# A change to a kernel

A Trainium2 kernel in raw Bass. Each change is traced through the code before it is run; then its result is given, and at the end why.

## The inputs

From the reference program:

~~~python
D_MODEL = 1024
BATCH = 1
SEQ = 256
DEPTH = 2
N_MIXERS = 2
N_META = 16
GRID_W = 64
NA_KH = 8
NA_KW = 16
NA_HEADS = 16
NA_HEAD_DIM = D_MODEL // NA_HEADS
DA_HEADS = 8
DA_HEAD_DIM = D_MODEL // (2 * DA_HEADS)
T5_BUCKETS = 32
T5_MAX_DIST = 128
Q_BLOCK = 128
D_FF = int(math.ceil(8 * D_MODEL / 3 / 128)) * 128
FFN_RES = 0.5
RMS_EPS = 1e-6
N_A_LAYERS = (DEPTH + 1) // 2
N_B_LAYERS = DEPTH // 2
DEPTH_2 = 1
MIX_WIDTH = D_MODEL
ATT_HEADS = 8
ATT_HEAD_DIM = 64
ATT_W = ATT_HEADS * ATT_HEAD_DIM
ROPE_DIM = ATT_HEAD_DIM // 4
ROPE_THETA = 500000.0
MOBA_BLOCK = 256
MOBA_TOPK = 3
Q_BLOCK_2 = 64
MLSTM_HEADS = 4
MLSTM_QK_DIM = 64
MLSTM_V_DIM = 128
ML_QK_W = MLSTM_HEADS * MLSTM_QK_DIM
ML_V_W = MLSTM_HEADS * MLSTM_V_DIM
MLSTM_CHUNK = 64
D_FF_2 = 4 * D_MODEL
EPS = 1e-6
IN_SPLITS = (ATT_W, ATT_W, ATT_W, ML_QK_W, ML_QK_W, ML_V_W, ML_V_W, MLSTM_HEADS, MLSTM_HEADS)
IN_WIDTH = 3 * ATT_W + 2 * ML_QK_W + 2 * ML_V_W + 2 * MLSTM_HEADS
_drawn_inputs = setup_inputs
def setup_inputs(seed=0):
    out = dict(first_inputs(seed))
    for name, value in second_inputs(seed + 1).items():
        if name != "x":
            out[name + "_2"] = value
    return out
def setup_inputs(seed=0):
    import zlib
    import numpy as np
    out = dict(_drawn_inputs(seed))
    spreads = {}
    factors = {'da_subln_g': 3.53,
     'g_mix_pre_2': 3.539,
     'b_igate_2': 64.0,
     'g_mlstm_out_2': 74.02,
     'g_mix_post_2': 16.738,
     'g_mlp_pre_2': 54.027,
     'g_mlp_post_2': 80.216}
    for name, (base, spread) in spreads.items():
        noise = np.random.default_rng([zlib.crc32(name.encode()), seed]).standard_normal(out[name].shape)
        drawn = base * np.exp(spread * noise) if base else spread * noise
        out[name] = __import__('jax').numpy.asarray(drawn.astype(out[name].dtype))
    for name, factor in factors.items():
        out[name] = (out[name] * factor).astype(out[name].dtype)
    return out
~~~

## The kernel

This version passes the check below. Parts that the changes do not touch are left out, as marked.

~~~python
import math
from contextlib import ExitStack
import numpy as np
import concourse.bass as bass
from concourse import mybir
ALU = mybir.AluOpType
ACT = mybir.ActivationFunctionType
AX_X = mybir.AxisListType.X
F32 = mybir.dt.float32
F32R = mybir.dt.float32r
I32 = mybir.dt.int32
P = 128
D = 1024
DC = D // P
NX = 256
NM = 16
NT = NX + NM
# ... lines 18 to 20 left out
EPS = 1e-6
# ... lines 22 to 35 left out
G_NA_BQKV = 96
G_NA_BO = 120
# ... lines 38 to 49 left out
NA, DA, MIX, MLP = 1, 4, 6, 7
SHARED_OUT = (DA,)
# ... lines 52 to 80 left out
def parts_of(phase_index):
# ... lines 82 to 84 left out
    if second and k not in (NA, DA, MIX):
# ... lines 86 to 93 left out
def program(nc, A, out):
    with ExitStack() as ctx:
        def sem(name):
            return ctx.enter_context(nc.semaphore(name))
        start = (nc.sbuf_base + 63) // 64 * 64
        cursor = [start]
        def sb(name, shape, dt=F32, at=None):
            cur = cursor if at is None else at
            t = nc.alloc_sbuf_tensor_at(name, shape, dt, offset=cur[0])
            cur[0] += (4 * int(np.prod(shape[1:])) + 63) // 64 * 64
            return t
# ... lines 105 to 117 left out
        sq = sb("sq", [P, 2, 2, NT])
        sq_sum = sb("sq_sum", [P, 2, NT])
        rstd = sb("rstd", [P, 2, NT])
        sd = sb("sd", [P, NT])
# ... lines 122 to 125 left out
        eps = sb("eps", [P, 2])
        warm = sb("warm", [P, 2])
        row_sums = sb("row_sums", [P, 32])
        row_recip = sb("row_recip", [P, 32])
        neg_max = sb("neg_max", [P, 32])
        meta_stat = sb("meta_stat", [NM, 3, 16])
        lam_in = sb("lam_in", [P, 4, 64])
# ... lines 133 to 138 stand in the diff
        assert end <= nc.sbuf_usable_end, (end, nc.sbuf_usable_end)
        c = [region]
        hid_hi = sb("hid_hi", [P, FC, NT], F32R, c)
        hid_lo = sb("hid_lo", [P, FC, NT], F32R, c)
# ... lines 143 to 146 left out
        x_rows = sb("x_rows", [P, 2, D], F32, c)
        meta_rows = sb("meta_rows", [NM, D], F32, c)
# ... lines 149 to 165 left out
        out_rows = sb("out_rows", [P, 2, D], F32, c)
        scaled_rows = sb("scaled_rows", [P, 2, D], F32, c)
        assert c[0] <= end
        c = [y_at]
        gain_wide = sb("gain_wide", [P, D], F32, c)
        assert c[0] <= z_at
        c = [sq_at]
        squares = sb("squares", [P, 512], F32, c)
# ... lines 174 to 185 left out
        v_rows = sb("v_rows", [P, 2, D], F32, c)
        v_meta = sb("v_meta", [NM, D], F32, c)
        o_meta = sb("o_meta", [NM, D], F32, c)
# ... lines 189 to 193 left out
        o_rows = sb("o_rows", [P, 2, D], F32, c)
# ... lines 195 to 199 left out
        turned = sb("turned", [P, 2, 3 * P], F32, c)
# ... lines 201 to 237 left out
        acc = ctx.enter_context(nc.psum_tensor("acc", [P, 2, 2, 512], F32))
        aux = ctx.enter_context(nc.psum_tensor("aux", [P, 4, 512], F32))
        acc_flat = acc[:, :, :, :].rearrange("p a b n -> p (a b) n")
# ... lines 241 to 298 left out
        row_rstd = sem("row_rstd")
        out_full = sem("out_full")
        mixers = {}
        for k, tag in ((NA, "na"), (DA, "da"), (MIX, "mix")):
# ... lines 303 to 309 stand in the diff
        meta_exp = sem("meta_exp")
        meta_turn = sem("meta_turn")
        meta_copied = sem("meta_copied")
        meta_pv = sem("meta_pv")
# ... lines 314 to 333 left out
        ml_mm = sem("ml_mm")
        ml_logw = sem("ml_logw")
        ml_exp = sem("ml_exp")
# ... lines 337 to 342 stand in the diff
        ml_gated = sem("ml_gated")
        def rows(w):
            return w.rearrange("(k p) n -> p k n", p=P)
        def source(phase_index, i, j):
            k, second = divmod(phase_index, 2)
            k0, nk = parts_of(phase_index)[j]
            if k in (NA, DA, MIX):
                first = {NA: A["na_w_qkv"][0], DA: A["da_w_qkv"][0], MIX: A["w_in_2"][0]}[k]
                last = {NA: A["na_w_o"][0], DA: A["da_w_o"][0], MIX: A["w_out_2"][0]}[k]
# ... lines 352 to 363 left out
        def attention_units(k):
            units = []
            if k == NA:
                for u in range(32):
                        t, hd = u // 2 % 2, u // 4 * 2 + u % 2
                        q = slice(64 * (hd % 2), 64 * (hd % 2) + 64)
                        o = acc_flat[:, 2 * t + hd // 8, 64 * (hd % 8):64 * (hd % 8) + 64]
                        units.append((proj[q, hd // 2, P * t:P * t + P], proj[q, 8 + hd // 2, 0:NT], NT,
                                      na_bias[:, hd, t, ::-1], 64 * hd, 64, 2, True, o))
            else:
                for hd in range(8):
                    for t in range(2):
                        q = slice(64 * (hd % 2), 64 * (hd % 2) + 64)
                        w = P * (t + 1)
                        o = acc_flat[:, 2 + t, 64 * hd:64 * hd + 64]
# ... lines 379 to 400 left out
        def wait(eng, s, value):
            if isinstance(value, int) and value <= 0:
                return
            eng.wait_ge(s, value)
        block = ctx.enter_context(nc.Block())
        @block.sync
        def _(sp):
            def load(phase_index, i, j):
# ... lines 409 to 412 left out
                wait(sp, panel_used, p - 3)
# ... lines 414 to 438 left out
            def value_blocks_in():
                sp.wait_ge(blocks_zeroed, 1)
                sp.wait_ge(mixers[NA]["vm_copied"], 1)
# ... lines 442 to 506 left out
        def _(pe):
# ... lines 508 to 731 left out
            def keep_warm(bank, count):
                for _ in range(count):
                    nc.tensor.matmul(bank[:, 0:P], ones[:, :], ones[:, :], start=True, stop=True)
            def turn_values(k, b):
# ... lines 736 to 756 left out
                if b == 3 and k != MIX:
# ... lines 758 to 761 left out
                    tr.then_inc(s["vm_turned"], 1)
# ... lines 763 to 782 left out
            def mix_attention():
# ... lines 784 to 786 left out
                side, rows_ = acc_flat[:, 0, :], acc_flat[:, 1, :]
                for step in range(n + 3):
                    if step < n:
                        q, kk, w, bias, v0, vw, nb, rest, o = units[step]
                        if step in (0, 8, 12):
                            pe.wait_ge(rope_done, {0: 4, 8: 6, 12: 8}[step])
                        wait(pe, s["logits"], step - 1)
                        if step % 3 == 1 or step > 11:
                            keep_warm(aux[:, step % 2, 3 * P:], 2)
                        nc.tensor.matmul(aux[:, step % 2, 0:w], q, kk, start=True, stop=True).then_inc(s["scores"], 1)
                    if step in (0, 3, 6, 9):
# ... lines 798 to 800 left out
                        wait(pe, ml_w, hd)
# ... lines 802 to 807 left out
                        wait(pe, ml_copied, hd)
# ... lines 809 to 815 left out
                    if step == 1:
                        pe.wait_ge(s["v_copied_act"], 2)
                    if step in (1, 2):
                        keep_warm(aux[:, 3, :], 4)
                    if step == 2:
                        pe.wait_ge(cols_copied, 2)
                    if step > n:
                        keep_warm(aux[:, 0, :], 3)
                    if 2 <= step <= n + 1:
                        u = step - 2
                        nb = units[u][6]
                        pe.wait_ge(s["probs"], u + 1)
                        wait(pe, s["turned_copied"], u - 1)
                        for b in range(nb):
                            tr = nc.tensor.transpose(aux[:, 2 + u % 2, P * b:P * b + P], probs[:, u % 3, P * b:P * b + P],
                                                     ident[:, :])
                        tr.then_inc(s["turned"], 1)
                    if step >= 3:
                        u = step - 3
# ... lines 835 to 845 stand in the diff
                        nc.tensor.matmul(rows_[:, 0:P + 1], wt[:, hd % 2, 0:P], v_ml[:, 0, hd, 0:P + 1],
                                         start=True, stop=True)
                        nc.tensor.matmul(rows_[:, NX:NX + P + 1], wt[:, hd % 2, P:NX], v_ml[:, 0, hd, 0:P + 1],
                                         start=True, stop=False)
                        nc.tensor.matmul(rows_[:, NX:NX + P + 1], wt[:, hd % 2, NX:3 * P], v_ml[:, 1, hd, 0:P + 1],
                                         start=False, stop=True).then_inc(ml_pv, 1)
            def mix_turn(c):
# ... lines 853 to 860 stand in the diff
                for t in range(2):
                    tr = nc.tensor.transpose(aux[:, c % 4, P * t:P * t + P], o_rows[:, t, P * c:P * c + P], ident[:, :])
                tr.then_inc(s["o_turned"], 1)
            def from_mix_heads():
                n = 2 * MIX + 1
# ... lines 866 to 873 stand in the diff
                        mix_turn(1)
                    if q == 3:
                        mix_turn(2)
                        mix_turn(3)
# ... lines 878 to 889 left out
            def na_early_scores(q):
                s = mixers[NA]
                if q == 2:
                    pe.wait_ge(s["vm_copied"], 1)
# ... lines 894 to 898 left out
            def da_scores(step):
                for u in (2 * step, 2 * step + 1):
                    q, kk, bias = da_unit(u)
                    nc.tensor.matmul(aux[:, u % 2, 0:NT], q, kk, start=True, stop=True).then_inc(mixers[DA]["scores"], 1)
            def da_early_scores(q):
                s = mixers[DA]
                if q == 2:
                    pe.wait_ge(s["vm_copied"], 1)
                    pe.wait_ge(acc_free, PHASES[2 * DA].a0 + 9)
# ... lines 908 to 911 left out
            def na_attention(between):
# ... lines 913 to 919 left out
                def blocks_add(g):
                    pe.wait_ge(keys_copied, g + 1)
                    pe.wait_ge(blocks_full, 16 * 16)
                    for t in range(2):
                        mm = nc.tensor.matmul(acc_flat[:, 2 * t + g, :], turned_meta[:, t, :], v_blocks[:, g, :],
                                              start=False, stop=True)
                    mm.then_inc(blocks_added, 1)
                for step in range(16 + 3):
# ... lines 928 to 940 left out
                    if 1 <= step <= 16:
                        pair = step - 1
                        wait(pe, s["turned_copied"], pair - 1)
# ... lines 944 to 949 left out
                        tr.then_inc(s["turned"], 1)
# ... lines 951 to 954 left out
                    if 2 <= step <= 17:
                        pair = step - 2
                        pe.wait_ge(s["turned_copied"], pair + 1)
# ... lines 958 to 963 left out
                        mm.then_inc(s["pv"], 1)
# ... lines 965 to 969 left out
            def da_attention():
                s = mixers[DA]
                for step in range(16 + 3):
                    if step == 3:
                        pe.wait_ge(acc_free, PHASES[2 * DA].a0 + 12)
# ... lines 975 to 1099 left out
        def _(act):
            def high(n, i, j, piece=0, pieces=1):
# ... lines 1102 to 1110 left out
                ins = nc.scalar.activation(w_hi[:, slot, w], raw[:, slot, w], ACT.Copy)
                if piece == pieces - 1:
                    ins.then_inc(w_hi_ready, 1)
            def square(event, pair, src, tokens, bias=None):
# ... lines 1115 to 1121 left out
                if bias is None:
                    nc.scalar.activation(dst, src, ACT.Square).then_inc(sq_ready, 1)
                else:
                    nc.scalar.activation(dst[:, 0, :], src[:, 0, :], ACT.Square, bias=bias[0])
                    nc.scalar.activation(dst[:, 1, :], src[:, 1, :], ACT.Square, bias=bias[1]).then_inc(sq_ready, 1)
            def square_half(k, m):
# ... lines 1128 to 1134 left out
                bias = gains[:, G_NA_BO + 6 + m:G_NA_BO + 7 + m] if k == NA else 0.0
                nc.scalar.activation(sq[:, 1, m, 0:tokens], acc[:, 1, m, 0:tokens], ACT.Square, bias=bias).then_inc(sq_ready, 1)
            loads = [0]
            def load_table(func):
                wait(act, table_loaded, loads[0])
                nc.scalar.activation(warm[:, 1:2], warm[:, 0:1], func).then_inc(table_loaded, 1)
                loads[0] += 1
            def deviation(k, tokens):
# ... lines 1143 to 1146 left out
                if k < MLP:
                    nc.scalar.activation(floor[:, 0:tokens], ps_post[:, 0:tokens], ACT.Identity, bias=eps[:, 1:2],
                                         scale=EPS / D).then_inc(floor_ready, 1)
            def deviation_in(k, tokens):
# ... lines 1151 to 1154 left out
                else:
                    act.wait_ge(variance_ready, k)
                    nc.scalar.activation(floor[:, 0:tokens], floor[:, 0:tokens], ACT.Sqrt).then_inc(sd_ready, 1)
            def high_part(k, c):
                g0, _, _, tokens, _ = SUBS[k]
                act.wait_ge(h_ready, DC * k + c + 1)
                nc.scalar.activation(x_hi[:, c, 0:tokens], h[:, c, 0:tokens], ACT.Copy,
                                     scale=gains[:, g0 + c:g0 + c + 1]).then_inc(x_hi_ready, 1)
# ... lines 1163 to 1171 left out
            def boundary(k):
# ... lines 1173 to 1184 left out
                if k + 1 not in (NA, DA, MIX, MLP):
                    load_table(ACT.Silu)
            def bodies(n, step):
                ph = PHASES[n]
                total = ph.panels // 4
                loop_to = total if n % 2 == 0 and n // 2 not in (NA, DA, MIX) else 1
# ... lines 1191 to 1201 left out
            def output_steps(n, k):
# ... lines 1203 to 1205 left out
                def step(i, j):
                    local = 4 * i + j
                    if local == 1:
                        load_table(ACT.Sqrt)
                    if (local + 1) % groups_of == 0 and local < last and k < MLP:
                        g = local // groups_of
                        act.wait_ge(panel_used, PHASES[n].p0 + local + 1)
                        bias = [gains[:, b:b + 1] for b in range(G_NA_BO + 2 * g, G_NA_BO + 2 * g + 2)] if k == NA else None
                        square(2 * k + 1, g, banks(n, 0, g)[:, :, 0:tokens] if k in SHARED_OUT else acc[:, g % 2, :, 0:tokens], tokens, bias)
                    if local <= last - 2 and (k not in SHARED_OUT or local > 0):
                        high(n, i, j + 2)
                    if local == last - 2 and k < MLP:
                        high(n, i, j + 3)
                        if k not in (NA, DA, MIX):
                            high(n, i, j + 4)
                    if local == last - 1 and k in (NA, DA, MIX):
                        high(n, i, j + 3)
                    if local == last and k < MLP:
                        boundary(k)
                bodies(n, step)
            def mix_attention():
# ... lines 1227 to 1233 stand in the diff
                        act.wait_ge(s["turned"], v + 1)
                        wait(act, s["pv"], v - 1)
                        nc.scalar.activation(turned[:, v % 2, 0:nb * P], aux[:, 2 + v % 2, 0:nb * P], ACT.Copy)\
                            .then_inc(s["turned_copied"], 1)
                    if u < n:
                        w = units[u][2]
                        act.wait_ge(s["logits"], u + 1)
                        wait(act, s["turned"], u - 2)
                        nc.scalar.activation(probs[:, u % 3, 0:w], logits[:, u % 2, 0:w], ACT.Exp, scale=-1.0,
                                             bias=neg_max[:, u:u + 1], accum_out=row_sums[:, u:u + 1])\
                            .then_inc(s["probs"], 1)
                    if u in (0, 3, 6, 9):
# ... lines 1246 to 1248 left out
                        nc.scalar.activation(ex[:, hd % 2, 0:NX], ex[:, hd % 2, 0:NX], ACT.Exp,
                                             bias=r_col[:, 0, hd:hd + 1])
                        nc.scalar.activation(ex[:, hd % 2, NX:3 * P], ex[:, hd % 2, NX:3 * P], ACT.Exp,
                                             bias=r_col[:, 1, hd:hd + 1]).then_inc(ml_exp, 1)
                    if u in (2, 5, 8, 11):
                        hd = u // 3
# ... lines 1255 to 1262 stand in the diff
                    between(u)
                    if u == 4:
                        act.wait_ge(panel_used, PHASES[2 * NA].p0 + 12)
                    na_exp(u)
            def na_exp(u):
                    s = mixers[NA]
                    act.wait_ge(s["logits"], u + 1)
                    wait(act, s["turned"], u // 2 - 7)
                    wait(act, meta_gathered, u - 15)
                    nc.scalar.activation(na_prob(u), logits[:, u % 2, :], ACT.Exp, scale=-1.0,
                                         bias=neg_max[:, u:u + 1], accum_out=row_sums[:, u:u + 1]).then_inc(s["probs"], 1)
            def da_exp(step):
                s = mixers[DA]
                for u in (2 * step, 2 * step + 1):
                    act.wait_ge(s["logits"], u + 1)
                    if u % 2 == 0:
                        wait(act, s["mixed"], step - 1)
                    nc.scalar.activation(da_probs[:, u % 4, :], logits[:, u % 2, :], ACT.Exp, scale=-1.0,
                                         bias=neg_max[:, u:u + 1], accum_out=row_sums[:, u:u + 1])\
                        .then_inc(s["probs"], 1)
            def da_attention():
                s = mixers[DA]
                def evict(idx):
                    t, hd = divmod(idx, 8)
                    act.wait_ge(s["pv"], idx + 1)
                    wait(act, s["stats"], idx - 7)
                    squares = sq[:, :, :, :].rearrange("p a b n -> p (a b n)")
                    scale = row_recip[:, 2 * idx:2 * idx + 1]
                    nc.scalar.activation(squares[:, P * (idx % 8):P * (idx % 8) + P], acc_flat[:, idx % 4, 0:P],
                                         ACT.Square, scale=scale, accum_out=stat[:, 0, idx:idx + 1]).then_inc(s["stats"], 1)
                    nc.scalar.activation(o_rows[:, t, P * hd:P * hd + P], acc_flat[:, idx % 4, 0:P], ACT.Copy,
                                         scale=scale).then_inc(s["evicted"], 1)
                for step in range(16 + 4):
                    if 2 <= step < 16:
                        da_exp(step)
                    if 2 <= step < 18:
                        idx = step - 2
                        act.wait_ge(s["turned_copied"], idx + 1)
                        wait(act, s["pv"], idx - 1)
                        nc.scalar.activation(da_turned[0:NM, idx % 2, 2 * P:3 * P], aux[0:NM, 2 + idx % 2, 2 * P:3 * P],
                                             ACT.Copy).then_inc(s["turned_rest"], 1)
                    if step == 18:
                        load_table(ACT.Sqrt)
                    if step >= 4:
                        evict(step - 4)
                act.wait_ge(s["stats"], 16)
            def values(k, b):
# ... lines 1310 to 1315 left out
                nc.scalar.activation(dst, src, ACT.Copy).then_inc(s["v_copied_act"], 1)
                if b == 3 and k != MIX:
                    act.wait_ge(s["vm_turned"], 1)
                    nc.scalar.activation(v_meta[:, :].rearrange("p (a n) -> p a n", a=2), aux[0:NM, 0:2, :],
                                         ACT.Copy).then_inc(s["vm_copied"], 1)
            def mix_part(i, j):
# ... lines 1322 to 1331 left out
                if (i, j) == (2, 1):
                    act.wait_ge(gate_step, 5)
                    nc.scalar.activation(gate[3][:, :], gate[2][:, :], ACT.Exp, scale=-1.0).then_inc(gate_act, 1)
                    act.wait_ge(gate_act, 1)
                    nc.scalar.activation(gate[2][:, :], gate[3][:, :], ACT.Ln, bias=ones[0:4, 0:1]).then_inc(gate_act, 1)
                if (i, j) == (2, 3):
                    act.wait_ge(gate_step, 11)
                    nc.scalar.activation(gate[10][:, :], gate[9][:, :], ACT.Exp, scale=-1.0).then_inc(gate_act, 1)
# ... lines 1340 to 1352 left out
            def first_high(p):
                act.wait_ge(raw_full[p], 16)
                nc.scalar.activation(w_hi[:, p, :], raw[:, p, :], ACT.Copy).then_inc(w_hi_ready, 1)
# ... lines 1356 to 1373 left out
            for k in range(8):
# ... lines 1375 to 1377 left out
                if k in (NA, DA, MIX):
                    s = mixers[k]
                    def step(i, j):
# ... lines 1381 to 1393 left out
                        if (i, j) == (2, 3) and k == DA:
                            da_exp(0)
                            da_exp(1)
                        if k == NA:
                            a = i * 4 + (ph.a0 + j)
                            act.wait_ge(acc_free, a + 1)
                            for m in range(2):
                                col = (2 - i) * 8 + 2 * j + m
                                ins = nc.scalar.activation(
                                    proj[:, col, :], z[:, j % 2, 0, m, :], ACT.Identity,
                                    bias=gains[:, G_NA_BQKV + col:G_NA_BQKV + col + 1])
                            ins.then_inc(s["proj"], 1)
                    bodies(n, step)
                    if k == NA:
# ... lines 1408 to 1413 left out
                        for c in range(8):
                            act.wait_ge(s["o_turned"], c + 1)
                            nc.scalar.activation(x_hi[:, c, :], aux[:, c % 4, 0:NT], ACT.Copy).then_inc(x_hi_ready, 1)
                        act.wait_ge(lam_step, 2)
                        nc.scalar.activation(lam[:, 2:4], lam[:, 0:2], ACT.Exp).then_inc(lam_exp, 1)
                    if k == DA:
                        da_attention()
                        nc.scalar.activation(stat[:, 1, :], stat[:, 0, :], ACT.Sqrt, bias=eps[:, 0:1],
                                             scale=1.0 / P).then_inc(s["sd"], 1)
                        for c in range(8):
                            act.wait_ge(s["o_turned"], c + 1)
                            nc.scalar.activation(x_hi[:, c, 0:NX], aux[:, c % 4, 0:NX], ACT.Copy,
# ... lines 1426 to 1434 stand in the diff
                                src = aux[:, c, 0:NX]
                            else:
                                act.wait_ge(ml_gated, q + 1)
                                src = gated[:, c % 2, :]
                            nc.scalar.activation(x_hi[:, c, 0:NX], src, ACT.Copy).then_inc(x_hi_ready, 1)
                    if k in SHARED_OUT:
                        high(n + 1, 0, 2)
                elif k == MLP:
                    def step(i, j):
# ... lines 1444 to 1446 left out
                        nc.scalar.activation(mlp_hi[:, bass.ds(i * 8 + 2 * j, 2), :], z[:, j % 2, 1, :, 0:NX], ACT.Copy)\
                            .then_inc(hid_hi_ready, 1)
                    bodies(n, step)
                else:
                    before = ffns.index(k) * FC // 2
                    def step(i, j):
# ... lines 1453 to 1458 left out
                        else:
                            act.wait_ge(hidf_ready, unit + 1)
                            nc.scalar.activation(hid_hi[:, bass.ds(i * 4 + (j // 2) * 2, 2), 0:tokens],
                                                 z[:, u, 1, :, 0:tokens], ACT.Copy).then_inc(hid_hi_ready, 1)
                    bodies(n, step)
                output_steps(n + 1, k)
            for t in range(2):
                for b in range(2):
                    q = 2 * t + b
                    act.wait_ge(quarter_done, q + 1)
                    wait(act, quarter_square, q)
                    nc.scalar.activation(squares[:, :], aux[:, q, :], ACT.Square, accum_out=stat[:, 0, q:q + 1])\
# ... lines 1471 to 1473 left out
                nc.scalar.activation(stat[:, 2, t:t + 1], stat[:, 0, 2 * t + 1:2 * t + 2], ACT.Sqrt,
                                     bias=stat[:, 1, t:t + 1], scale=1.0 / D).then_inc(row_sd, 1)
        @block.vector
        def _(dve):
# ... lines 1478 to 1487 left out
            def reciprocal(k, tokens):
                dve.wait_ge(sd_ready, 2 * k + 1)
                nc.vector.reciprocal(rstd[:, 0, 0:tokens], floor[:, 0:tokens]).then_inc(rstd_ready, 1)
                dve.wait_ge(rstd_ready, max(2 * k, 1))
# ... lines 1492 to 1497 left out
            def add_squares(event, pair, tokens):
                dve.wait_ge(sq_ready, squares_before(event) + pair + 1)
                wait(dve, sq_added, additions(event) + pair - 1)
                nc.vector.tensor_tensor(sq_sum[:, :, 0:tokens], sq_sum[:, :, 0:tokens], sq[:, pair % 2, :, 0:tokens],
                                        ALU.add).then_inc(sq_added, 1)
# ... lines 1503 to 1517 left out
            def residual(k):
                tokens = SUBS[k][4]
                for m in range(2):
                    dve.wait_ge(sq_ready, squares_before(2 * k + 1) + 4 + m)
                    ins = scaled_y(k, 6 + m, acc[:, 1, m, 0:tokens], tokens)
                ins.then_inc(acc_free, 1)
# ... lines 1524 to 1552 left out
            def unscale_h(k, part):
                tokens = SUBS[k][3]
                if part == 0:
                    nc.vector.reciprocal(rstd[:, 1, 0:tokens], sd[:, 0:tokens]).then_inc(rstd_ready, 1)
# ... lines 1557 to 1586 left out
            def evacuate(n, i, j, tokens, dst, p, factor=None):
# ... lines 1588 to 1594 left out
                if factor is None:
                    ins = nc.vector.tensor_tensor(dst, src, spread(0, tokens), ALU.mult)
                else:
                    ins = nc.vector.scalar_tensor_tensor(out=dst, in0=src, scalar=factor, in1=spread(0, tokens),
                                                         op0=ALU.mult, op1=ALU.mult)
                ins.then_inc(acc_free, 1)
            def bodies(n, step):
                ph = PHASES[n]
                total = ph.panels // 4
                loop_to = total if n % 2 == 0 and n // 2 not in (NA, DA, MIX) else 1
# ... lines 1605 to 1617 left out
            def output_steps(n, k):
# ... lines 1619 to 1622 left out
                def step(i, j):
                    local = 4 * i + j
                    if (local + 1) % groups_of == 0 and local < last and k < MLP:
                        g = local // groups_of
                        dve.wait_ge(sq_ready, squares_before(2 * k + 1) + g + 1)
                        for m in range(2):
                            ins = scaled_y(k, 2 * g + m, (banks(n, 0, g) if k in SHARED_OUT else acc[:, g % 2, :, :])[:, m, 0:tokens], tokens)
                        ins.then_inc(acc_free, 1)
                    if local <= last - 2 and (k not in SHARED_OUT or local > 0):
                        low(n, i, j + 2)
                    if local == last - 2 and k < MLP:
                        low(n, i, j + 3)
                        if k not in (NA, DA, MIX):
                            low(n, i, j + 4)
                    if local == last - 1 and k in (NA, DA, MIX):
# ... lines 1638 to 1640 left out
                    if k > 0 and k not in (NA, DA, MIX) and 4 <= local < 9:
# ... lines 1642 to 1645 left out
            def mask_bias(g):
                dve.wait_ge(bias_full[g], 16 * 16)
                dve.wait_ge(mask_full, 16 * 3)
                for hd in range(4 * g, 4 * g + 4):
                    b = na_bias[:, hd, :, NM:NT].rearrange("p t (y x) -> p t y x", y=4)
                    nc.vector.tensor_tensor(b, b, na_mask[:, :].unsqueeze(1).unsqueeze(1).broadcast_to([P, 2, 4, GRID_W]),
                                            ALU.add).then_inc(masked, 2)
# ... lines 1653 to 1656 left out
                                      aux[:, b, :].rearrange("p (c t n) -> p c t n", c=2, t=2))\
                    .then_inc(s["v_copied"], 1)
            def mix_attention():
                s = mixers[MIX]
# ... lines 1661 to 1669 stand in the diff
                        dve.wait_ge(s["scores"], u + 1)
                        wait(dve, s["probs"], u - 1)
                        nc.vector.tensor_tensor_reduce(
                            out=logits[:, u % 2, 0:w], in0=aux[:, u % 2, 0:w], in1=bias, scale=-1.0,
                            scalar=3e38, op0=ALU.add, op1=ALU.min, accum_out=neg_max[:, u:u + 1])\
                            .then_inc(s["logits"], 1)
                    if u in (0, 3, 6, 9):
                        hd = u // 3
                        dve.wait_ge(ml_mm, hd + 1)
                        nc.vector.tensor_tensor(ex[:, hd % 2, 0:NX], rows_[:, 0:NX], causal_t[:, :], ALU.add)
                        nc.vector.tensor_tensor(ex[:, hd % 2, NX:3 * P], rows_[:, P:NX], causal_t[:, 0:P], ALU.add)\
# ... lines 1681 to 1683 left out
                    if u in (1, 4, 7, 10):
                        hd = u // 3
                        dve.wait_ge(ml_exp, hd + 1)
                        wait(dve, ml_pv, hd - 1)
# ... lines 1688 to 1696 left out
                    if u == 12:
                        dve.wait_ge(ml_copied, 4)
                        nc.vector.tensor_copy(den, ml_num[:, :, :, P:P + 1].rearrange("p h t n -> p h (t n)"))\
                            .then_inc(ml_norm, 1)
                        dve.wait_ge(ml_norm, 1)
                        nc.vector.scalar_tensor_tensor(out=den2, in0=den, scalar=-1.0, in1=den, op0=ALU.mult,
# ... lines 1703 to 1743 stand in the diff
                size = FULL * CW // 2
                w = slice(half * size, half * size + size)
                dve.wait_ge(w_hi_ready, PHASES[n].p0 + local + 1)
                ins = nc.vector.tensor_tensor(w_lo[:, slot, w], raw[:, slot, w], w_hi[:, slot, w].bitcast(F32), ALU.subtract)
                if half:
                    ins.then_inc(w_lo_ready, 1)
# ... lines 1750 to 1762 left out
            def na_logits(u):
                s = mixers[NA]
                dve.wait_ge(s["scores"], u + 1)
                wait(dve, s["probs"], u - 1)
                nc.vector.tensor_tensor_reduce(
                    out=logits[:, u % 2, :], in0=aux[:, u % 2, 0:NT], in1=attention_units(NA)[u][3], scale=-1.0,
                    scalar=3e38, op0=ALU.add, op1=ALU.min, accum_out=neg_max[:, u:u + 1]).then_inc(s["logits"], 1)
            def da_logits(u):
                s = mixers[DA]
                q, kk, bias = da_unit(u)
                dve.wait_ge(s["scores"], u + 1)
                wait(dve, s["probs"], u - 1)
                nc.vector.tensor_tensor_reduce(
                    out=logits[:, u % 2, :], in0=aux[:, u % 2, 0:NT], in1=bias, scale=-1.0,
                    scalar=3e38, op0=ALU.add, op1=ALU.min, accum_out=neg_max[:, u:u + 1]).then_inc(s["logits"], 1)
            def na_attention(between):
                s = mixers[NA]
                def keys_copy(g):
                    dve.wait_ge(keys_turned, g + 1)
                    wait(dve, blocks_added, g)
                    nc.vector.tensor_copy(turned_meta[:, :, :], aux[:, 0:2, 3 * P:4 * P]).then_inc(keys_copied, 1)
                for pair in range(16 + 1):
# ... lines 1785 to 1790 left out
                    if pair >= 1:
                        v = pair - 1
                        dve.wait_ge(s["turned"], v + 1)
                        wait(dve, s["pv"], v - 1)
                        if v == 1:
                            dve.wait_ge(s["proj"], 12)
                        nc.vector.tensor_copy(turned_pair[:, v % 2, :], aux[:, 2 + v % 2, :]).then_inc(s["turned_copied"], 1)
                keys_copy(1)
            def da_attention():
                s = mixers[DA]
                def weights(idx, part):
                    u = 2 * idx
                    if part == 0:
                        dve.wait_ge(s["probs"], u + 2)
                        nc.vector.reciprocal(row_recip[:, u:u + 2], row_sums[:, u:u + 2]).then_inc(s["weighted"], 1)
                    else:
                        dve.wait_ge(s["weighted"], 2 * idx + 1)
                        nc.vector.scalar_tensor_tensor(
                            out=row_recip[:, u + 1:u + 2], in0=row_sums[:, u:u + 1], scalar=lam[:, 5:6],
                            in1=row_recip[:, u + 1:u + 2], op0=ALU.mult, op1=ALU.mult).then_inc(s["weighted"], 1)
                def mix(idx):
                    u = 2 * idx
                    dve.wait_ge(s["weighted"], 2 * idx + 2)
                    wait(dve, s["turned"], idx - 1)
                    nc.vector.scalar_tensor_tensor(
                        out=da_mix[:, idx % 2, :], in0=da_probs[:, (u + 1) % 4, :], scalar=row_recip[:, u + 1:u + 2],
                        in1=da_probs[:, u % 4, :], op0=ALU.mult, op1=ALU.add).then_inc(s["mixed"], 1)
                for step in range(16 + 2):
# ... lines 1819 to 1823 left out
                    if step >= 2:
                        idx = step - 2
                        dve.wait_ge(s["turned"], idx + 1)
                        wait(dve, s["pv"], idx - 1)
                        nc.vector.tensor_copy(da_turned[:, idx % 2, 0:2 * P], aux[:, 2 + idx % 2, 0:2 * P])\
                            .then_inc(s["turned_copied"], 1)
                    if 1 <= step < 17:
                        mix(step - 1)
            def evict_rows(k, first, tiles=(0, 1)):
                s = mixers[k]
                units = slice(2 * first, 2 * first + 16)
                if 0 in tiles:
                    if k == NA:
                        dve.wait_ge(blocks_added, first // 8 + 1)
                    else:
                        dve.wait_ge(s["pv"], 2 * first + 16)
                    nc.vector.reciprocal(row_recip[:, units], row_sums[:, units]).then_inc(s["o_step"], 1)
# ... lines 1841 to 1844 left out
                for t in tiles:
                    bank = acc_flat[:, 2 * t + first // 8, :] if k == NA else acc_flat[:, 2 + t, :]
                    if k == NA:
                        for b in range(2):
                            ins = nc.vector.tensor_tensor(
# ... lines 1850 to 1971 left out
            for k in range(8):
# ... lines 1973 to 1975 left out
                if k in (NA, DA, MIX):
# ... lines 1977 to 2020 left out
                    if k == NA:
# ... lines 2022 to 2024 left out
                        def meta_part(u):
                            if u == 6:
                                dve.wait_ge(meta_scores, 1)
                                for odd in range(2):
                                    ins = nc.vector.tensor_tensor(
# ... lines 2030 to 2234 left out
    for hd in range(4):
# ... lines 2236 to 2261 left out
~~~

## The check

Each version is built for the chip and then run in the instruction-level simulator with its race detector on. The run must end, and the outputs must be finite and agree with the reference within bounds. A version can fail by a data race, a semaphore race, a deadlock, NaN or inf, wrong values, a read of memory that it has not written, or a refusal by the build. The simulator fills memory that was never written with NaN and refuses most reads of bytes that still belong to an earlier tile. The race detector takes semaphore waits and drains, with what follows from them, as order. Queue order serves between TensorE's matmuls and transposes, except in the row-tile case below; on another engine it does not order a compute instruction's write after an earlier compute instruction's read, whatever the distance. It also counts as data races, when nothing orders them, two engines on one PSUM bank and 32-partition quadrant, reads included; two matmuls from different row tiles of one tiling mode into one bank and quadrant; and two Pool instructions in which different Q7 cores both read or both write the same 16 partitions, the cores being counted from each operand's start partition. A wait on an engine's compute instruction covers its earlier compute instructions. Most reads of SBUF or PSUM bytes last written under another tensor's name are refused, padding included.

## Change 1, to the kernel above

~~~diff
--- before.py
+++ after.py
@@ -133,6 +133,7 @@
         lam = sb("lam", [P, 8])
         stat = sb("stat", [P, 4, 16])
         na_mask = sb("na_mask", [P, GRID_W])
+        root = sb("root", [P, 4, 8])
         region = cursor[0]
         bias_at = region + 2 * FC * NT * 4
         end = bias_at + 32 * NT * 4
@@ -303,7 +304,7 @@
             names = ["v_turned", "v_copied", "v_copied_act", "scores", "logits", "probs", "turned", "turned_copied", "pv",
                      "evicted", "o_step", "o_turned"]
             names += {NA: ["proj", "vm_turned", "vm_copied"],
-                      DA: ["vm_turned", "vm_copied", "turned_rest", "stats", "weighted", "mixed", "sd"], MIX: ["last_turned"]}[k]
+                      DA: ["vm_turned", "vm_copied", "turned_rest", "stats", "weighted", "mixed", "sd"], MIX: []}[k]
             mixers[k] = {n: sem(f"{tag}_{n}") for n in names}
         meta_scores = sem("meta_scores")
         meta_step = sem("meta_step")
@@ -337,6 +338,8 @@
         ml_w = sem("ml_w")
         ml_pv = sem("ml_pv")
         ml_copied = sem("ml_copied")
+        ml_root = sem("ml_root")
+        ml_done = sem("ml_done")
         ml_norm = sem("ml_norm")
         ml_den = sem("ml_den")
         sig_ready = sem("sig_ready")
@@ -835,11 +838,14 @@
                         if u == 0:
                             pe.wait_ge(acc_free, PHASES[2 * MIX].a0 + 12)
                         q, kk, w, bias, v0, vw, nb, rest, o = units[u]
-                        pe.wait_ge(*((s["turned_copied"], u + 1) if u < n - 1 else (s["last_turned"], 1)))
+                        pe.wait_ge(s["turned_copied"], u + 1)
                         for b in range(nb):
                             mm = nc.tensor.matmul(o, turned[:, u % 2, P * b:P * b + P], v_rows[:, b, v0:v0 + vw],
                                                   start=b == 0, stop=b == nb - 1)
                         mm.then_inc(s["pv"], 1)
+                    if step == n + 1:
+                        mix_turn(4)
+                        mix_turn(5)
                     if step in (2, 5, 8, 11):
                         hd = step // 3
                         pe.wait_ge(ml_w, hd + 1)
@@ -853,8 +859,7 @@
                 s = mixers[MIX]
                 if c == 4:
                     pe.wait_ge(s["logits"], 16)
-                    keep_warm(aux[:, 0, :], 3)
-                    pe.wait_ge(ml_norm, 9)
+                    pe.wait_ge(ml_done, 2)
                 if c < 4:
                     pe.wait_ge(s["evicted"], 2)
                     pe.wait_ge(ml_gated, c + 1)
@@ -866,8 +871,8 @@
                 ph = PHASES[n]
                 slot = ph.p0 % SLOTS
                 pe.wait_ge(w_lo_ready, ph.p0 + 1)
-                for c in (4, 5, 6, 7):
-                    mix_turn(c)
+                mix_turn(6)
+                mix_turn(7)
                 for q, c in enumerate(mix_heads):
                     if q == 2:
                         mix_turn(0)
@@ -1227,7 +1232,7 @@
                 s = mixers[MIX]
                 units = attention_units(MIX)
                 n = len(units)
-                for u in range(n + 1):
+                for u in range(n + 2):
                     if u >= 2:
                         v = u - 2
                         nb = units[v][6]
@@ -1255,8 +1260,11 @@
                         act.wait_ge(ml_pv, hd + 1)
                         nc.scalar.activation(
                             ml_num[:, hd, :, 0:P + 1],
-                            acc_flat[:, 1, :].rearrange("p (t n) -> p t n", t=2)[:, :, 0:P + 1], ACT.Copy)\
-                            .then_inc(ml_copied, 1)
+                            acc_flat[:, 1, :].rearrange("p (t n) -> p t n", t=2)[:, :, 0:P + 1], ACT.Copy)
+                        for t in range(2):
+                            ins = nc.scalar.activation(squares[:, P * t:P * t + P], acc_flat[:, 1, NX * t:NX * t + P], ACT.Square,
+                                                       accum_out=stat[:, 0, 2 * hd + t:2 * hd + t + 1])
+                        ins.then_inc(ml_copied, 1)
             def na_attention(between):
                 s = mixers[NA]
                 for u in range(4, 32):
@@ -1426,9 +1434,6 @@
                                                  scale=gains[:, G_SUBLN:G_SUBLN + 1]).then_inc(x_hi_ready, 1)
                     if k == MIX:
                         mix_attention()
-                        act.wait_ge(ml_norm, 5)
-                        nc.scalar.activation(stat[:, 1, 0:8], stat[:, 0, 0:8], ACT.Sqrt, bias=eps[:, 0:1],
-                                             scale=1.0 / P).then_inc(ml_norm, 1)
                         for q, c in enumerate(mix_heads):
                             if c < 4:
                                 act.wait_ge(s["o_turned"], q + 1)
@@ -1661,9 +1666,8 @@
                 units = attention_units(MIX)
                 n = len(units)
                 side, rows_ = acc_flat[:, 0, :], acc_flat[:, 1, :]
-                den, den2 = (stat[:, n_, 0:8].rearrange("p (h t) -> p h t", t=2) for n_ in (0, 1))
+                den, den2 = (stat[:, n_, 0:8].rearrange("p (h t) -> p h t", t=2) for n_ in (3, 1))
                 hm = o_rows[:, :, 512:D].rearrange("p t (h n) -> p h t n", n=P)
-                squares = sq[:, :, :, :].rearrange("p a b n -> p (a b n)")[:, 0:D]
                 for u in range(n + 1):
                     if u < n:
                         q, kk, w, bias, v0, vw, nb, rest, o = units[u]
@@ -1703,41 +1707,42 @@
                                                        op1=ALU.max).then_inc(ml_norm, 1)
                         dve.wait_ge(ml_norm, 2)
                         nc.vector.tensor_tensor(den, den2, floor_col[:, :, :].rearrange("p t h -> p h t"), ALU.max)\
-                            .then_inc(ml_den, 1)
-                        dve.wait_ge(ml_den, 1)
-                        nc.vector.reciprocal(stat[:, 3, 0:8], stat[:, 0, 0:8]).then_inc(ml_norm, 1)
+                            .then_inc(ml_norm, 1)
                         dve.wait_ge(ml_norm, 3)
-                    if u in (12, 13):
-                        t = u - 12
-                        ins = nc.vector.tensor_tensor(
+                        nc.vector.reciprocal(stat[:, 2, 0:8], stat[:, 3, 0:8]).then_inc(ml_norm, 1)
+                        dve.wait_ge(ml_norm, 4)
+                        nc.vector.tensor_tensor(stat[:, 1, 0:8], stat[:, 2, 0:8], stat[:, 2, 0:8], ALU.mult).then_inc(ml_norm, 1)
+                        dve.wait_ge(ml_norm, 5)
+                        nc.vector.scalar_tensor_tensor(out=stat[:, 3, 0:8], in0=stat[:, 1, 0:8], scalar=1.0 / P,
+                                                       in1=stat[:, 0, 0:8], op0=ALU.mult, op1=ALU.mult).then_inc(ml_norm, 1)
+                        dve.wait_ge(ml_norm, 6)
+                        nc.vector.tensor_scalar(root[:, 0, :], stat[:, 3, 0:8], EPS, None, ALU.add).then_inc(ml_norm, 1)
+                        dve.wait_ge(ml_norm, 7)
+                        nc.vector.tensor_scalar(root[:, 1, :].bitcast(I32), root[:, 0, :].bitcast(I32), 1, None,
+                                                ALU.arith_shift_right).then_inc(ml_norm, 1)
+                        dve.wait_ge(ml_norm, 8)
+                        nc.vector.tensor_scalar(root[:, 2, :].bitcast(I32), root[:, 1, :].bitcast(I32), -1, 0x5f3759df,
+                                                ALU.mult, ALU.add).then_inc(ml_norm, 1)
+                    if u == 13:
+                        dve.wait_ge(ml_norm, 9)
+                        for turn in range(3):
+                            nc.vector.tensor_tensor(root[:, 1, :], root[:, 2, :], root[:, 2, :], ALU.mult).then_inc(ml_root, 1)
+                            dve.wait_ge(ml_root, 4 * turn + 1)
+                            nc.vector.scalar_tensor_tensor(out=root[:, 3, :], in0=root[:, 1, :], scalar=-0.5, in1=root[:, 0, :],
+                                                           op0=ALU.mult, op1=ALU.mult).then_inc(ml_root, 1)
+                            dve.wait_ge(ml_root, 4 * turn + 2)
+                            nc.vector.tensor_scalar(root[:, 1, :], root[:, 3, :], 1.5, None, ALU.add).then_inc(ml_root, 1)
+                            dve.wait_ge(ml_root, 4 * turn + 3)
+                            nc.vector.tensor_tensor(root[:, 2, :], root[:, 2, :], root[:, 1, :], ALU.mult).then_inc(ml_root, 1)
+                            dve.wait_ge(ml_root, 4 * turn + 4)
+                        nc.vector.tensor_tensor(stat[:, 3, 0:8], stat[:, 2, 0:8], root[:, 2, :], ALU.mult).then_inc(ml_root, 1)
+                    if u in (14, 15):
+                        t = u - 14
+                        dve.wait_ge(ml_root, 13)
+                        nc.vector.tensor_tensor(
                             hm[:, :, t, :], ml_num[:, :, t, 0:P],
                             stat[:, 3, 0:8].rearrange("p (h t) -> p h t", t=2)[:, :, t].unsqueeze(2)
-                            .broadcast_to([P, 4, P]), ALU.mult)
-                        if u == 13:
-                            ins.then_inc(ml_norm, 1)
-                    if u == 14:
-                        dve.wait_ge(ml_norm, 4)
-                        for t in range(2):
-                            nc.vector.tensor_tensor(
-                                squares.rearrange("p (h t n) -> p h t n", h=4, t=2)[:, :, t, :],
-                                hm[:, :, t, :], hm[:, :, t, :], ALU.mult).then_inc(ml_den, 1)
-                    if u == 15:
-                        dve.wait_ge(ml_den, 3)
-                        nc.vector.reduce_sum(stat[:, 0, 0:8].rearrange("p (h t) -> p h t", t=2),
-                                             squares.rearrange("p (h t n) -> p h t n", h=4, t=2), AX_X)\
-                            .then_inc(ml_norm, 1)
-                    if u == n:
-                        dve.wait_ge(s["turned"], n)
-                        wait(dve, s["pv"], n - 2)
-                        nc.vector.tensor_copy(turned[:, 1, 0:2 * P], aux[:, 3, 0:2 * P]).then_inc(s["last_turned"], 1)
-                        dve.wait_ge(ml_norm, 6)
-                        nc.vector.reciprocal(stat[:, 2, 0:8], stat[:, 1, 0:8]).then_inc(ml_norm, 1)
-                        dve.wait_ge(ml_norm, 7)
-                        for t in range(2):
-                            nc.vector.tensor_tensor(
-                                hm[:, :, t, :], hm[:, :, t, :],
-                                stat[:, 2, 0:8].rearrange("p (h t) -> p h t", t=2)[:, :, t].unsqueeze(2)
-                                .broadcast_to([P, 4, P]), ALU.mult).then_inc(ml_norm, 1)
+                            .broadcast_to([P, 4, P]), ALU.mult).then_inc(ml_done, 1)
             def low_half(half):
                 n, local = next_panel(2 * MIX, 13)
                 slot = (PHASES[n].p0 + local) % SLOTS
~~~

### Trace

1. The hunks in order:
 - New SBUF `root` [P,4,8], 128 B per partition.
 - `last_turned` is dropped from MIX; `ml_root` and `ml_done` are added.
 - PE: the last unit's PV now waits on `turned_copied`. `mix_turn(4)` and `mix_turn(5)` move to `step == n + 1`. `mix_turn(4)` waits on `ml_done` 2 and loses its own `keep_warm`. Of turns 4 to 7, `from_mix_heads` keeps only 6 and 7.
 - ACT: the loop runs to `n + 2`; each head adds two Square activations with accumulators into `stat[:,0]`; the Sqrt on `stat` is gone.
 - DVE: `den` moves to `stat[:,3]`, a bit-trick rsqrt with Newton steps is added, `hm` is written once, and `last_turned` is gone.

2. Space: `root` shifts `region` and `end` by 128 B. The total cannot be formed because the table of earlier tensors is partly left out, and the growth is small.

3. Last unit's copy. n = 16. The ACT loop now has u = 0..17. At u = 17, v = 15: it waits `turned` 16 and `pv` 14, copies `aux[:,3]` to `turned[:,1]`, and raises `turned_copied` to 16. At step 18 PE waits `turned_copied` 16 for u = 15. PE raises `turned` 16 at step 17 (u = 15) and `pv` 14 at step 16 (u = 13). Does PE block at step 17 on something that ACT must still do? Besides `probs` 16 and `turned_copied` 15, which ACT raises at u = 15 and u = 16, it waits `logits` 16 and `ml_done` 2. The last two come from DVE, which needs `scores` 16 (step 15), `probs` 14 for u = 15 (ACT u = 14) and `ml_copied` 4 (ACT u = 11). None needs PE past step 17, so no cycle forms.

4. ACT squares. `squares` is not local in ACT's `mix_attention`, so it is the [P,512] tensor at `sq_at`; columns 0:256 are written. The input is `acc_flat[:,1,256t:256t+128]`, the numerators produced under `ml_pv`. Does PE overwrite bank 1 too early? `ml_copied` moved to the last Square, and PE has `wait(pe, ml_copied, hd)`. That also orders head hd+1's rewrite of `squares` after head hd's, through `ml_pv`. Nothing printed reads `squares` in MIX, and the later `sq` reads follow writes under `sq` by `square`. Accumulator columns 2hd+t match the `(h t)` layout.

5. DVE chain at u = 12. `ml_copied` 4 covers `stat[:,0]`. The counts are: den copy 1, abs 2, max 3, reciprocal into `stat[:,2]` 4, square into `stat[:,1]` 5, product into `stat[:,3]` 6, `root[:,0]` 7, shift 8, magic 9. Each read has a wait on its producer, and each overwrite (`stat[:,1]` after the max read it, `stat[:,3]` after the reciprocal) sits behind the reader's count. `ml_norm` now has one incrementing engine.

6. Is the integer step harmful? The Trainium skill's VectorE page says integer operands go through fp32, exact only below 2^24. The magic subtraction on values near 1e9 is therefore rounded to about 64 to 128 units. As a starting guess that is about 1e-5 relative, well below the trick's own few percent, and the result fits int32.

7. Newton at u = 13. Turn 0 gives `ml_root` 1, 2, 3, 4; turn 1 gives 5..8; turn 2 gives 9..12; the final product gives 13. Waits `4*turn+1..4` match, and `root[:,1]` is rewritten only after its reader's count. Three turns take 3.4% to about 0.2%, then 5e-6, then fp32 noise. At u = 14 and 15 `ml_root` 13 is awaited and `hm` gets t = 0 and 1, raising `ml_done` to 2. Algebraically num/den·rsqrt(mean(num²)/den²+EPS) is the old result.

8. Moved turns. At step 17, after the PV of u = 14, `mix_turn(4)` writes `aux[:, c % 4, P*t:...]` with c = 4: bank 0, columns 0:256. `mix_turn(5)` writes bank 1, columns 0:256. Are the score banks free? `logits` 16 shows that DVE has read them all. `o_rows` columns 512:768 are ready through `ml_done` 2. Each turn raises `o_turned`, giving 1 and 2.

9. Does anything in the PE loop write banks 0 and 1 after step 17? `range(n + 3)` still has step 18. The unchanged lines there are `if step > n: keep_warm(aux[:, 0, :], 3)`. At step 17 this runs before `mix_turn(4)` and is harmless. At step 18 it runs again, after `mix_turn(4)`. `keep_warm` does `matmul(bank[:, 0:P], ones, ones, start=True, stop=True)`, so it targets `aux[:,0,0:128]`, exactly the t = 0 half of chunk 4. The skill's PSUM page says a first-flag matmul overwrites the data, and TensorE writes land in issue order. Columns 0:128 of bank 0 then hold sums of ones (128, if `ones` is all one) instead of head 0's transposed values for tokens 0..127.

10. Is chunk 4 consumed before step 18? PE reaches that `keep_warm` directly after `mix_turn(5)` with no wait between, and nothing there waits for a reader. In the earlier code the turns came after the whole attention loop, so these matmuls never followed a live transpose. The consumer goes through `gated`: ACT waits `ml_gated` for c ≥ 4 and copies `gated[:, c % 2, :]`. The DVE line that reads bank 0 is left out.

11. Race or wrong value? If the DVE gate waits only on `o_turned` 1, its read is unordered against step 18's matmuls, which would be a race. If DVE first runs `evict_rows` for MIX, it waits `s["pv"]` 16, which PE raises after step 18's `keep_warm`; then the read is ordered after the overwrite and sees wrong data every time. The deciding order is in left-out lines. `mix_turn(0)` needs `evicted` 2 early, and in the old PE order `pv` 16 always preceded `o_turned` 1, so evicting first is the natural placement and cost nothing.

12. Turns 6 and 7 use banks 2 and 3 after `turned_copied` 16 was awaited, so ACT's reads are done.

13. Weighing: the rsqrt chain, the accumulators and the moved copy hold. The certain fault is step 18's `keep_warm` over chunk 4's first 128 columns in `aux` bank 0. It corrupts one mLSTM head for half the tokens with finite values, far from the reference. A race report on that bank is the nearest alternative, depending on the unseen DVE order. The forecast is finite wrong values.

Verdict before the run: it gives wrong values (chance of passing: 4 in 100).

### Result

The version failed with a data race.

~~~text
PsumBankConflict: PSUM bank conflict (core 0): DVE READ(aux) and the earlier PE WRITE(aux) both use PSUM bank 4, partitions 0-31, and nothing orders them: the earlier instruction is PE instruction #9254 and engine DVE is only synchronized with PE instructions through #9249.
Prior Instruction I-8693 :  PE Matmult out=[dt.float32@aux_set:[[2048, 128], [1, 128]]] in=[dt.float32@ones_64_set:[[128, 128], [1, 128]], dt.float32@ones_64_set:[[128, 128], [1, 128]]] start_tensor_calc=True stop_tensor_calc=True tile_size=(128, 128) tile_position=(0, 0) 
Current Instruction I-13356 : DVE TensorScalarPtr wait:S[mix_o_turned]>=1 out=[dt.float32@gated_132_set:[[512, 128], [1, 256]]] in=[dt.float32@aux_set:[[2048, 128], [1, 256]], dt.float32@gains_62_set+160:[[165, 128], [1, 1]], dt.float32@proj_101_set+5440:[[6528, 128], [1, 256]]] op0=AluOpType.mult reverse0=False op1=AluOpType.mult reverse1=False apply_transpose=False is_tensor_scalar_addr=False is_scalar_tensor_tensor=True is_tensor_tensor_scan=False negate_second_output=False  update:S[ml_gated]++1
~~~

## Trying a fix

Step 9 found this fault: PE #9254, I-8693, is step 18's keep_warm on bank 4, `aux[:, 0, :]`; I-13356 reads it after only `mix_o_turned` 1, which reaches #9249. That warm-up needs a free bank: `aux[:, 2, :]`, released by `turned_copied` 15.

~~~diff
--- before.py
+++ after.py
@@ -824,5 +824,5 @@
                         pe.wait_ge(cols_copied, 2)
                     if step > n:
-                        keep_warm(aux[:, 0, :], 3)
+                        keep_warm(aux[:, 2 * (step - n - 1), :], 3)
                     if 2 <= step <= n + 1:
                         u = step - 2
~~~

Step 17 still warms bank 0 before chunk 4 arrives. Step 18 warms `aux[:, 2, :]`, whose last reader, the copy of unit 14, is covered by the wait for `turned_copied` 15; `mix_turn(6)` overwrites it later in queue order. No count or space total changes. What remains is the change itself: the untested integer step of the root, the Newton accuracy, and left-out uses of `stat` and `squares`, which the race may have hidden. Chance of passing: 85 in 100.

The patched version passed the check.

The run confirms that moving step 18's warm-up to `aux[:, 2, :]` removes the reported conflict and that the rest of change 1, root and accumulators included, passes with it; the patched version was not run on a chip. It cures the fault: chunk 4 is no longer overwritten, and no wait is added. It gives up nothing of the change and keeps all three warm matmuls. No second place shows the same slip.

## Why change 1 failed

The deciding rule, two engines on one bank and quadrant with nothing ordering them, comes from the check. Before the change, the turns stood in `from_mix_heads`, behind every warm matmul of the loop, and that order in PE's queue protected these lines.

A chip may be harmed, depending on timing: the Trainium skill's PSUM page reports `PSUM_COLLISION` and wrong reads for this pairing, and the matmuls also overwrite chunk 4 (not run).

The trace in hindsight. Steps 9 and 10 reached the cause. Step 11 then took the wrong branch. It leaned towards DVE waiting for `pv` 16 before gating chunk 4, and called this "the natural placement"; step 13 then forecast on that order and left the race as "the nearest alternative".

The printed lines supply no such edge. The DVE gate itself stands in left-out lines; the message shows that it waits for `mix_o_turned` 1 and that DVE is ordered only after PE instructions through #9249. `mix_turn` waits `evicted` only `if c < 4`, and chunks 4 and 5 were moved ahead of the last PV, so `o_turned` 1 can rise, and its consumer can start, before `pv` 16. Before `mix_turn(4)` the waits are `logits` 16 and `ml_done` 2; after it no PE wait before the warm matmuls involves the reader. On those lines the race ranked first, with the overwrite of step 9 as its companion.

The patched version lacks that overwrite too, since step 18's warm matmuls now write bank 2 of `aux`, which chunk 4 does not use. Step 3 has a slip without effect: `probs` 14 is raised at ACT's u = 13, not 14.

To carry over. When a PE write is hoisted into a loop, run the rest of that trip and the later trips for writes into the same PSUM bank, filler matmuls such as `keep_warm` included, and look for a wait on the reader before them. With no such wait printed, rank the unordered access above a value error that needs an assumed order.
